# Rotary embedding: five separate batch tiles replaced by one ring buffer, with a three-batch load and an explicit order for all GpSimd DMAs

A Trainium2 kernel in Tile, reviewed for correctness before it was run.

## The reference

~~~python
import numpy as np
def setup_inputs():
    batch, seq_len, num_heads, head_dim = (8, 2048, 16, 64)
    return {'x': np.random.randn(batch, seq_len, num_heads, head_dim).astype(np.float32), 'cos': np.random.randn(seq_len, head_dim // 2).astype(np.float32), 'sin': np.random.randn(seq_len, head_dim // 2).astype(np.float32)}
def reference(x: np.ndarray, cos: np.ndarray, sin: np.ndarray) -> np.ndarray:
    head_dim = x.shape[-1]
    x1 = x[..., :head_dim // 2].copy()
    x2 = x[..., head_dim // 2:].copy()
    cos = cos[None, :, None, :].copy()
    sin = sin[None, :, None, :].copy()
    out1 = x1 * cos - x2 * sin
    out2 = x1 * sin + x2 * cos
    return np.concatenate([out1, out2], axis=-1).astype(np.float32)
import numpy as _np_drawn
_drawn = setup_inputs
def setup_inputs():
    _np_drawn.random.seed(165775339)
    return _drawn()
~~~

## The kernel before

This version passed the check below.

~~~python
from contextlib import ExitStack
import concourse.bass as bass
import concourse.tile as tile
from concourse import bass_utils, mybir
from concourse._compat import with_exitstack
@with_exitstack
def kernel_body(
    ctx: ExitStack,
    tc: tile.TileContext,
    x: bass.AP,
    cos: bass.AP,
    sin: bass.AP,
    out: bass.AP,
):
    nc = tc.nc
    f16 = mybir.dt.float16
    f32 = mybir.dt.float32
    B, S, H, D = x.shape
    Dh = D // 2
    P = nc.NUM_PARTITIONS
    J = S // P
    NBUF = 5
    const_pool = ctx.enter_context(tc.tile_pool(name="rope_const", bufs=1))
    io_pool = ctx.enter_context(tc.tile_pool(name="rope_io", bufs=NBUF))
    tmp_pool = ctx.enter_context(tc.tile_pool(name="rope_tmp", bufs=1))
    JA = 2
    head = const_pool.tile([P, JA, H, D], f32)
    x0 = x[0].rearrange("(p j) h d -> p j (h d)", j=J)
    sin_f = const_pool.tile([P, J, Dh], f32)
    cos_f = const_pool.tile([P, J, Dh], f32)
    cos_h = const_pool.tile([P, J, Dh], f16)
    sin_h = const_pool.tile([P, J, D], f16)
    nc.sync.dma_start(out=sin_f, in_=sin.rearrange("(p j) d -> p j d", j=J))
    nc.sync.dma_start(
        out=head.rearrange("p j h d -> p (j h d)"),
        in_=x0[:, 0:JA, :].rearrange("p j f -> p (j f)"),
    )
    nc.sync.dma_start(out=cos_f, in_=cos.rearrange("(p j) d -> p j d", j=J))
    loads = []
    def load(b):
        xt = io_pool.tile([P, J, H, D], f16)
        j0 = JA if b == 0 else 0
        dma = nc.gpsimd.dma_start(
            out=xt[:, j0:J, :, :].rearrange("p j h d -> p (j h d)"),
            in_=x[b].rearrange("(p j) h d -> p j (h d)", j=J)[:, j0:J, :].rearrange("p j f -> p (j f)"),
        )
        loads.append(dma)
        return xt
    def store(b, xt, j0=0):
        return nc.gpsimd.dma_start(
            out=out[b].rearrange("(p j) h d -> p j (h d)", j=J)[:, j0:J, :].rearrange("p j f -> p (j f)"),
            in_=xt[:, j0:J, :, :].rearrange("p j h d -> p (j h d)"),
        )
    def rotate(xt, j0, j1):
        v = tmp_pool.tile([P, J, H, D], f16)
        n = j1 - j0
        js = slice(j0, j1)
        shape = [P, n, H, 2, Dh]
        sin_b = sin_h[:, js, :].rearrange("p j (e d) -> p j e d", e=2).unsqueeze(2).to_broadcast(shape)
        cos_b = cos_h[:, js, :].unsqueeze(2).to_broadcast([P, n, 2 * H, Dh])
        xe = xt[:, js, :, :].rearrange("p j h (e d) -> p j h e d", e=2)
        nc.vector.tensor_mul(
            out=v[:, js, :, :].rearrange("p j h (e d) -> p j h e d", e=2),
            in0=xe[:, :, :, ::-1, :],
            in1=sin_b,
        )
        xw = xt[:, js, :, :].rearrange("p j h (e d) -> p j (h e) d", d=Dh)
        nc.vector.tensor_mul(out=xw, in0=xw, in1=cos_b)
        xa = xt[:, js, :, :].rearrange("p j h d -> p (j h d)")
        nc.vector.tensor_add(out=xa, in0=xa, in1=v[:, js, :, :].rearrange("p j h d -> p (j h d)"))
    tiles = [load(b) for b in range(NBUF - 1)]
    nc.scalar.copy(
        out=tiles[0][:, 0:JA, :, :].rearrange("p j h d -> p (j h d)"),
        in_=head.rearrange("p j h d -> p (j h d)"),
    )
    nc.scalar.copy(out=sin_h[:, :, Dh:D], in_=sin_f)
    nc.scalar.mul(out=sin_h[:, :, 0:Dh], in_=sin_f, mul=-1.0)
    nc.scalar.copy(out=cos_h, in_=cos_f)
    rotate(tiles[0], 0, JA)
    def part(b, j0, j1):
        return (
            out[b].rearrange("(p j) h d -> p j (h d)", j=J)[:, j0:j1, :].rearrange("p j f -> p (j f)"),
            tiles[b][:, j0:j1, :, :].rearrange("p j h d -> p (j h d)"),
        )
    def store_rows(b, j0, j1):
        dst, src = part(b, j0, j1)
        return nc.gpsimd.dma_start(out=dst, in_=src)
    first = store_rows(0, 0, 1)
    tc.add_manual_dep(
        first.ins,
        loads[NBUF - 2].ins.name,
        mybir.DependencyInfo(mybir.DependencyClass.NoSync, mybir.DependencyReason.DATA),
        reason="order of the ring",
    )
    tiles.append(load(NBUF - 1))
    tc.add_manual_dep(
        loads[NBUF - 1].ins,
        first.ins.name,
        mybir.DependencyInfo(mybir.DependencyClass.NoSync, mybir.DependencyReason.DATA),
        reason="order of the ring",
    )
    for b in range(B):
        rotate(tiles[b], JA if b == 0 else 0, J)
        if b < B - 1:
            st = store(b, tiles[b], 1 if b == 0 else 0)
            if b == 0:
                tc.add_manual_dep(
                    st.ins,
                    first.ins.name,
                    mybir.DependencyInfo(mybir.DependencyClass.NoSync, mybir.DependencyReason.DATA),
                    reason="order of the ring",
                )
        if b + NBUF < B:
            tiles.append(load(b + NBUF))
    dst, src = part(B - 1, 0, 9)
    gate = nc.gpsimd.dma_start(out=dst, in_=src)
    dst, src = part(B - 1, 9, J - JA)
    rest = nc.gpsimd.dma_start(out=dst, in_=src)
    tc.add_manual_dep(
        rest.ins,
        gate.ins.name,
        mybir.DependencyInfo(mybir.DependencyClass.NoSync, mybir.DependencyReason.DATA),
        reason="order of the ring",
    )
    dst, src = part(B - 1, J - JA, J)
    nc.scalar.copy(out=head.rearrange("p j h d -> p (j h d)"), in_=src)
    end = nc.sync.dma_start(out=dst, in_=head.rearrange("p j h d -> p (j h d)"))
    tc.add_manual_dep(
        end.ins,
        gate.ins.name,
        mybir.DependencyInfo(mybir.DependencyClass.Sync, mybir.DependencyReason.DATA),
        reason="the last rows go out behind this part",
    )
_INS = ['x', 'cos', 'sin']
_OUTS = [((8, 2048, 16, 64), 'float32')]
def kernel(**inputs):
    import numpy as _np
    import concourse.bacc as _bacc
    import concourse.tile as _tile
    from concourse import mybir as _mybir
    from concourse.bass_utils import run_bass_kernel_spmd as _run
    nc = _bacc.Bacc("TRN2", target_bir_lowering=False, num_devices=1)
    arrays, args = {}, []
    for name in _INS:
        a = _np.ascontiguousarray(inputs[name])
        if a.dtype.kind in "iu":
            a = a.astype(_np.int64)
        arrays[f"in_{name}_dram"] = a
        args.append(nc.dram_tensor(f"in_{name}_dram", a.shape, _mybir.dt.from_np(a.dtype), kind="ExternalInput").ap())
    for i, (shape, dtype) in enumerate(_OUTS):
        dt = _mybir.dt.from_np(_np.dtype(dtype))
        args.append(nc.dram_tensor(f"out_{i}_dram", shape, dt, kind="ExternalOutput").ap())
    with _tile.TileContext(nc) as tc:
        kernel_body(tc, *args)
    r = _run(nc, [arrays], core_ids=[0])
    got = tuple(r.results[0][f"out_{i}_dram"] for i in range(len(_OUTS)))
    return got[0]
~~~

## The change

The kernel keeps its fp16 rotary arithmetic but holds all five batch slots in one SBUF tile, `buf`, addressed by `b % NBUF`. Adjacent slots can then be filled by one DMA, and batches 1 to 3 arrive in a single `load(1, 3)`. Every GpSimd DMA passes through `in_ring`, which fixes the queue order of loads and stores. The batch loop is written out so that each load sits at a chosen point between the stores, and the last two rows still leave through the sync queue.

~~~diff
--- before.py
+++ after.py
@@ -20,9 +20,9 @@
     P = nc.NUM_PARTITIONS
     J = S // P
     NBUF = 5
     const_pool = ctx.enter_context(tc.tile_pool(name="rope_const", bufs=1))
-    io_pool = ctx.enter_context(tc.tile_pool(name="rope_io", bufs=NBUF))
+    io_pool = ctx.enter_context(tc.tile_pool(name="rope_io", bufs=1))
     tmp_pool = ctx.enter_context(tc.tile_pool(name="rope_tmp", bufs=1))
     JA = 2
     head = const_pool.tile([P, JA, H, D], f32)
     x0 = x[0].rearrange("(p j) h d -> p j (h d)", j=J)
@@ -35,102 +35,97 @@
         out=head.rearrange("p j h d -> p (j h d)"),
         in_=x0[:, 0:JA, :].rearrange("p j f -> p (j f)"),
     )
     nc.sync.dma_start(out=cos_f, in_=cos.rearrange("(p j) d -> p j d", j=J))
-    loads = []
-    def load(b):
-        xt = io_pool.tile([P, J, H, D], f16)
-        j0 = JA if b == 0 else 0
-        dma = nc.gpsimd.dma_start(
-            out=xt[:, j0:J, :, :].rearrange("p j h d -> p (j h d)"),
-            in_=x[b].rearrange("(p j) h d -> p j (h d)", j=J)[:, j0:J, :].rearrange("p j f -> p (j f)"),
-        )
-        loads.append(dma)
-        return xt
-    def store(b, xt, j0=0):
-        return nc.gpsimd.dma_start(
-            out=out[b].rearrange("(p j) h d -> p j (h d)", j=J)[:, j0:J, :].rearrange("p j f -> p (j f)"),
-            in_=xt[:, j0:J, :, :].rearrange("p j h d -> p (j h d)"),
-        )
-    def rotate(xt, j0, j1):
+    buf = io_pool.tile([P, NBUF, J, H, D], f16)
+    ring = []
+    def in_ring(dma):
+        if ring:
+            tc.add_manual_dep(
+                dma.ins,
+                ring[-1].ins.name,
+                mybir.DependencyInfo(mybir.DependencyClass.NoSync, mybir.DependencyReason.DATA),
+                reason="order of the ring",
+            )
+        ring.append(dma)
+        return dma
+    def load(b, n=1):
+        k = b % NBUF
+        if n == 1:
+            j0 = JA if b == 0 else 0
+            dst = buf[:, k, j0:J, :, :].rearrange("p j h d -> p (j h d)")
+            src = x[b].rearrange("(p j) h d -> p j (h d)", j=J)[:, j0:J, :].rearrange("p j f -> p (j f)")
+        else:
+            dst = buf[:, k : k + n, :, :, :].rearrange("p b j h d -> p b (j h d)")
+            src = x[b : b + n].rearrange("b (p j) h d -> p b (j h d)", j=J)
+        in_ring(nc.gpsimd.dma_start(out=dst, in_=src))
+    def store(b, n=1, j0=0, j1=J):
+        k = b % NBUF
+        if n == 1:
+            src = buf[:, k, j0:j1, :, :].rearrange("p j h d -> p (j h d)")
+            dst = out[b].rearrange("(p j) h d -> p j (h d)", j=J)[:, j0:j1, :].rearrange("p j f -> p (j f)")
+        else:
+            src = buf[:, k : k + n, :, :, :].rearrange("p b j h d -> p b (j h d)")
+            dst = out[b : b + n].rearrange("b (p j) h d -> p b (j h d)", j=J)
+        return in_ring(nc.gpsimd.dma_start(out=dst, in_=src))
+    def rotate(b, j0=0, j1=J):
         v = tmp_pool.tile([P, J, H, D], f16)
         n = j1 - j0
         js = slice(j0, j1)
+        xt = buf[:, b % NBUF, js, :, :]
         shape = [P, n, H, 2, Dh]
         sin_b = sin_h[:, js, :].rearrange("p j (e d) -> p j e d", e=2).unsqueeze(2).to_broadcast(shape)
         cos_b = cos_h[:, js, :].unsqueeze(2).to_broadcast([P, n, 2 * H, Dh])
-        xe = xt[:, js, :, :].rearrange("p j h (e d) -> p j h e d", e=2)
+        xe = xt.rearrange("p j h (e d) -> p j h e d", e=2)
         nc.vector.tensor_mul(
             out=v[:, js, :, :].rearrange("p j h (e d) -> p j h e d", e=2),
             in0=xe[:, :, :, ::-1, :],
             in1=sin_b,
         )
-        xw = xt[:, js, :, :].rearrange("p j h (e d) -> p j (h e) d", d=Dh)
+        xw = xt.rearrange("p j h (e d) -> p j (h e) d", d=Dh)
         nc.vector.tensor_mul(out=xw, in0=xw, in1=cos_b)
-        xa = xt[:, js, :, :].rearrange("p j h d -> p (j h d)")
+        xa = xt.rearrange("p j h d -> p (j h d)")
         nc.vector.tensor_add(out=xa, in0=xa, in1=v[:, js, :, :].rearrange("p j h d -> p (j h d)"))
-    tiles = [load(b) for b in range(NBUF - 1)]
+    load(0)
+    load(1, 3)
     nc.scalar.copy(
-        out=tiles[0][:, 0:JA, :, :].rearrange("p j h d -> p (j h d)"),
+        out=buf[:, 0, 0:JA, :, :].rearrange("p j h d -> p (j h d)"),
         in_=head.rearrange("p j h d -> p (j h d)"),
     )
     nc.scalar.copy(out=sin_h[:, :, Dh:D], in_=sin_f)
     nc.scalar.mul(out=sin_h[:, :, 0:Dh], in_=sin_f, mul=-1.0)
     nc.scalar.copy(out=cos_h, in_=cos_f)
-    rotate(tiles[0], 0, JA)
-    def part(b, j0, j1):
-        return (
-            out[b].rearrange("(p j) h d -> p j (h d)", j=J)[:, j0:j1, :].rearrange("p j f -> p (j f)"),
-            tiles[b][:, j0:j1, :, :].rearrange("p j h d -> p (j h d)"),
-        )
-    def store_rows(b, j0, j1):
-        dst, src = part(b, j0, j1)
-        return nc.gpsimd.dma_start(out=dst, in_=src)
-    first = store_rows(0, 0, 1)
-    tc.add_manual_dep(
-        first.ins,
-        loads[NBUF - 2].ins.name,
-        mybir.DependencyInfo(mybir.DependencyClass.NoSync, mybir.DependencyReason.DATA),
-        reason="order of the ring",
-    )
-    tiles.append(load(NBUF - 1))
-    tc.add_manual_dep(
-        loads[NBUF - 1].ins,
-        first.ins.name,
-        mybir.DependencyInfo(mybir.DependencyClass.NoSync, mybir.DependencyReason.DATA),
-        reason="order of the ring",
-    )
-    for b in range(B):
-        rotate(tiles[b], JA if b == 0 else 0, J)
-        if b < B - 1:
-            st = store(b, tiles[b], 1 if b == 0 else 0)
-            if b == 0:
-                tc.add_manual_dep(
-                    st.ins,
-                    first.ins.name,
-                    mybir.DependencyInfo(mybir.DependencyClass.NoSync, mybir.DependencyReason.DATA),
-                    reason="order of the ring",
-                )
-        if b + NBUF < B:
-            tiles.append(load(b + NBUF))
-    dst, src = part(B - 1, 0, 9)
-    gate = nc.gpsimd.dma_start(out=dst, in_=src)
-    dst, src = part(B - 1, 9, J - JA)
-    rest = nc.gpsimd.dma_start(out=dst, in_=src)
-    tc.add_manual_dep(
-        rest.ins,
-        gate.ins.name,
-        mybir.DependencyInfo(mybir.DependencyClass.NoSync, mybir.DependencyReason.DATA),
-        reason="order of the ring",
-    )
-    dst, src = part(B - 1, J - JA, J)
-    nc.scalar.copy(out=head.rearrange("p j h d -> p (j h d)"), in_=src)
+    rotate(0, 0, JA)
+    store(0, 1, 0, 1)
+    load(4)
+    rotate(0, JA, J)
+    store(0, 1, 1, J)
+    rotate(1)
+    store(1)
+    load(5)
+    load(6)
+    rotate(2)
+    store(2)
+    rotate(3)
+    store(3)
+    load(7)
+    rotate(4)
+    store(4)
+    rotate(5)
+    store(5)
+    rotate(6)
+    gate = store(6)
+    rotate(7)
+    store(7, 1, 0, J - JA)
+    last = buf[:, 7 % NBUF, J - JA : J, :, :].rearrange("p j h d -> p (j h d)")
+    dst = out[B - 1].rearrange("(p j) h d -> p j (h d)", j=J)[:, J - JA : J, :].rearrange("p j f -> p (j f)")
+    nc.scalar.copy(out=head.rearrange("p j h d -> p (j h d)"), in_=last)
     end = nc.sync.dma_start(out=dst, in_=head.rearrange("p j h d -> p (j h d)"))
     tc.add_manual_dep(
         end.ins,
         gate.ins.name,
         mybir.DependencyInfo(mybir.DependencyClass.Sync, mybir.DependencyReason.DATA),
-        reason="the last rows go out behind this part",
+        reason="the last rows go out behind batch 6",
     )
 _INS = ['x', 'cos', 'sin']
 _OUTS = [((8, 2048, 16, 64), 'float32')]
 def kernel(**inputs):
~~~

## The check

The check is the build for the chip, then a run in the instruction-level simulator with its race detector on. The run must end, and the outputs must be finite and agree with the reference within bounds. The ways it can end:

A. it passes
B. a data race: two accesses to the same memory (SBUF, PSUM or DRAM) that nothing orders, a PSUM bank conflict among them
C. a semaphore race: a wait that different increments can meet, or an increment or clear that is not ordered with a wait and can change what the wait sees
D. deadlock or hang: instructions wait on each other for ever, whether the build finds the cycle, the simulator stops, or the run times out
E. NaN or inf turns up in an output or on the way
F. wrong values: finite, but they differ from the reference by more than the check allows
G. a read of memory that was never written or still holds another tile's data, or an access out of bounds
H. the build refuses the kernel: no space, an operand or instruction that the hardware rules do not allow, or a check of the builder such as low-precision accumulation
I. the chip stops the program with an error

## The review, before the run

**Space.** `buf` is 5·16·16·64·2 B = 160 KiB per partition with `bufs=1`, the same as five 32 KiB tiles before. `v` takes 32 KiB. The constants take 8 (`head`) + 2 + 2 + 1 + 2 = 15 KiB. The total is 207 KiB, unchanged, and it fitted before.

**Slot reuse (the main new risk).** Pool slots no longer separate a store from the next load of the same memory. Tile's access history on the sub-regions of `buf` must do that.
- `load(5)` writes slot 0. Its readers, `store(0, 1, 0, 1)` and `store(0, 1, 1, J)`, both come earlier in the code, so it gets a WAR wait on both.
- `load(6)` writes slot 1 after `store(1)`.
- `load(7)` writes slot 2 after `store(2)`.
- Slots 3 and 4 are never refilled.

Every neighbouring pair in the ring touches different bytes: load(5)/store(1) are slots 0/1, load(6)/load(5) are 1/0, load(7)/store(3) are 2/3, store(4)/load(7) are 4/2. No `NoSync` edge coincides with a data dependence, so the tracked waits stand.

**Three-batch load.** The destination is `buf[:, 1:4]` as `p b (j h d)`, shape [128, 3, 16384]. The source is `x[1:4]` as `p b (j h d)`, the same shape. The partition is dim 0 and the last dim is contiguous. A row is 64 KiB fp32, the same run the old full-batch load had. There are 384 rows, about 24 data descriptors per DMA engine, which is small. The fp32-to-fp16 cast remains on GpSimd, where the Trainium skill's DMA page requires casts to be issued.
`rotate(1)` waits for the whole transfer. `rotate(2)` and `rotate(3)` follow on the same in-order engine.

**Deadlock.** The ring is L0, L1-3, S0a, L4, S0b, S1, L5, L6, S2, S3, L7, S4, S5, S6, S7. Each DMA depends only on earlier code: `load(6)` blocks the queue until S1 lands, and S1 needs only `rotate(1)`. Tile's own edges and the manual ones all point backwards in program order, so even conservative overlap tracking could not close a cycle. `v` with one slot is written in code order and released by each `tensor_add`.

**Semaphores.** There are 15 GpSimd DMAs over 8 software DMA lanes. If lanes are assigned in turn, DMA i shares with i+8, such as S2 with L0, L7 with S0a and S6 with S1. Each earlier partner has already been waited for, directly or through VectorE, before the later one starts. `end` waits for `gate` (S6) by a `Sync` edge.

**Coverage.** Batch 0 rows 0–1 come from `head` through the ScalarE copy and rows 2–15 from `load(0)`. Its stores cover row 0, then 1–15. Batches 1–6 are whole. Batch 7 stores rows 0–13, and rows 14–15 go through `head` and `end`. No row is missing or written twice. `end` and S7 are unordered but touch disjoint DRAM rows, as `rest` and `end` did before.

**Head reuse.** The final copy into `head` comes after its earlier read in the code, so Tile's access history orders it behind that read, and `end` waits for it.

**Operands.** `xt = buf[:, b % NBUF, js, :, :]` drops the slot dim, so every VectorE pattern keeps its old free dims and steps. The reversed `::-1` view stays inside its slot. The row grows to 81920 elements, but that is the partition step, not a later element step.

**Numerics and uninitialised reads.** The fp16 arithmetic and its order per element are unchanged. Every rotate reads only rows filled beforehand.

The least trusted place is the reuse of slots inside one tile, `load(5)` to `load(7)`, with the [128, 3, 16384] cast DMA next. Neither yields a concrete fault.

Chances: A 87%, B 4%, C 1%, D 2%, E 0.5%, F 1.5%, G 1%, H 2.5%, I 0.5%.

Forecast: A

## The result

The version passed the check. It also gave the right result on a Trainium2 chip.

## Which parts matter

Each of these was run through the same check:

- the change without its part at lines 24 to 24 (from `io_pool = ctx.enter_context(tc.tile_pool(name="rope_io", bufs=NBUF))`) of the kernel before: was refused by the build ("ValueError: Not enough space for pool "rope_io" with 800 kb per partition, max_allocated=0 in MemoryType.SB. There was 192.84375 kb per partition left /   Pool allocated at kernel.py:24 /   line 149, in kernel: kernel_body(tc, *args)")

## Why

The version passed, so what follows explains why each risky place holds. Beyond the pass itself, only the space question is decided by a run.

**Space.** `buf = io_pool.tile([P, NBUF, J, H, D], f16)` moves the factor of five from the pool into the shape: 5·16·16·64·2 B is 160 KiB per partition. `io_pool = ctx.enter_context(tc.tile_pool(name="rope_io", bufs=1))` must change with it. The run that kept `bufs=NBUF` was refused with "Not enough space for pool "rope_io" with 800 kb per partition", which is 5 × 160, against "192.84375 kb per partition left". That remainder fits 15 KiB of constants taken from 207.84375 KiB. After 160 for `buf` and 32 for `v`, about 0.84 KiB stays free.

**Reuse of a slot.** Three loads overwrite used bytes. `load(5)` fills slot 0 and stands after both stores of batch 0. `load(6)` fills slot 1 after `store(1)`, and `load(7)` fills slot 2 after `store(2)`. Slots 3 and 4 are filled once. With no pool release between uses, the order comes from the access history of `buf`: each load waits for the stores that read its slot, and the later rotate waits for the load.

The order of the code therefore carries the meaning. If `load(5)` stood above `store(0, 1, 1, J)`, the store would become the reader of the new batch, and rows of batch 5 would go to `out[0]`: finite and wrong (not run).

**The ring edges.** `in_ring` adds a `NoSync` edge from each GpSimd DMA to the one before it. Such an edge fixes issue order and makes nothing wait for data. The Trainium skill's page "DMA: Bandwidth & Descriptors" says that placing two DMAs on one queue does not order their data; only the completion semaphore does. All fourteen neighbouring pairs touch different bytes (L5/L6 are slots 0/1, S3/L7 are 3/2), so no edge stands where a real wait is needed. What a `NoSync` edge on a truly dependent pair would do is not run.

**No cycle.** Besides the stores, which wait for their rotates, the queue can block at `load(5)`, `load(6)` and `load(7)`. `load(6)` stands behind `store(1)` in the ring and waits for it; `store(1)` waits for `rotate(1)`, which needs `load(1, 3)`, the second DMA of the ring. `load(7)` waits for `store(2)` in the same way. Every wait points to earlier code. A slip that breaks this is a manual edge pointing forwards, for instance one that held `store(1)` behind `load(6)` (not run).

**The wide load.** `load(1, 3)` uses k = 1 and n = 3, so `buf[:, k : k + n, :, :, :]` covers slots 1 to 3. The `p` index is dim 0 on both sides, and in `buf` the `b` dim is a step inside the partition. `load(4, 2)` would ask for slots 4 and 5 of a tile whose last slot is 4, out of bounds (not run); the code calls `load(4)` and `load(5)` separately.

**The last rows.** `store(7, 1, 0, J - JA)` covers rows 0 to 13 and `end` covers 14 and 15 from `head`. They write different DRAM rows, so leaving them unordered is safe. The `Sync` edge from `gate` to `end` delays `end`; no data passes between the two.

The evidence does not show the waits that were emitted, the DMA lanes assigned, or how finely accesses to `buf` are tracked. Whole-tile tracking would add waits on earlier code, which should close no cycle but would cost overlap (not run).

## On a chip

The version also gave the right result on a Trainium2 chip, so the pass is not the simulator's alone. That is one reported result: by the Trainium skill's page "DMA: Bandwidth & Descriptors", data of DMAs on one queue is ordered only by completion semaphores, so other timings rest on the waits argued from the code above. Nothing shown gives speed.

## The review in hindsight

The forecast was right. The deciding step was to list the whole ring of 15 DMAs, name the stores that each of `load(5)`, `load(6)` and `load(7)` must follow, and then check that "No `NoSync` edge coincides with a data dependence". That addresses two ways in which this rewrite could have lost an ordering.

The space sum was also correct: 160 + 32 + 15 = 207 KiB. It rested on "it fitted before", which is valid because the bytes are unchanged. The refused run now supplies the limit and shows that the margin is under 1 KiB.

The semaphore paragraph hangs on "If lanes are assigned in turn". The review states the condition openly, and nothing shown confirms or refutes it. No step in the review turned out to be wrong.

## What to carry to other kernels

When several pool slots are folded into one tile, change `bufs` and the shape together and add up the bytes per partition: here the old count with the new shape asked for 800 kb and was refused. Then, for each refill, find every earlier reader of that region and check that it stands before the refill in the code. Where queue order is pinned by edges that carry no wait, list the pairs that share bytes, neighbours or not, and check that each has a real wait on completion, since by the DMA page placing both DMAs on one queue is not a substitute for it.
